# A change to a kernel

A Trainium2 kernel in raw Bass. Each change is traced through the code before it is run; then its result is given, and at the end why.

## The inputs

From the reference program:

~~~python
D_MODEL = 1024
BATCH = 1
SEQ = 512
DEPTH = 2
N_MIXERS = 2
N_MLA_LAYERS = (DEPTH + 1) // 2
N_DIFF_LAYERS = DEPTH // 2
MLA_NOPE = 128
MLA_ROPE = 64
MLA_V = 128
MLA_HEADS = D_MODEL // MLA_V
MLA_Q_LORA = 384
MLA_KV_LORA = 256
MLA_ROPE_THETA = 10000.0
DIFF_HEAD_DIM = 64
DIFF_HEADS = D_MODEL // (2 * DIFF_HEAD_DIM)
DIFF_ROT_DIM = DIFF_HEAD_DIM // 4
ROPE_THETA = 500000.0
D_FF = 4 * D_MODEL
Q_BLOCK = 128
DEEPNORM_ALPHA = (2 * DEPTH) ** 0.25
DEEPNORM_BETA = (8 * DEPTH) ** -0.25
LN_EPS = 1e-5
RMS_EPS = 1e-6
CHUNK = 64
FOX_HEADS = 8
FOX_HEAD_DIM = D_MODEL // FOX_HEADS
RET_HEADS = 4
RET_QK_DIM = D_MODEL // RET_HEADS
RET_V_DIM = 2 * D_MODEL // RET_HEADS
D_FF_2 = -(-8 * D_MODEL // (3 * 256)) * 256
ROPE_BASE = 10000.0
EPS = 1e-6
N_FOX_LAYERS = (DEPTH + 1) // 2
N_RET_LAYERS = DEPTH // 2
_drawn_inputs = setup_inputs
def setup_inputs(seed=0):
    out = dict(first_inputs(seed))
    for name, value in second_inputs(seed + 1).items():
        if name != "x":
            out[name + "_2"] = value
    return out
def setup_inputs(seed=0):
    import zlib
    import numpy as np
    out = dict(_drawn_inputs(seed))
    spreads = {}
    factors = {'mla_q_norm': 8.0,
     'mla_kv_norm': 8.0,
     'diff_lambda_q2': 8.0,
     'diff_subln': 5.651,
     'final_norm_2': 23.687,
     'norm_ffn_2': 2.692,
     'norm_mix_2': 2.89}
    for name, (base, spread) in spreads.items():
        noise = np.random.default_rng([zlib.crc32(name.encode()), seed]).standard_normal(out[name].shape)
        drawn = base * np.exp(spread * noise) if base else spread * noise
        out[name] = __import__('jax').numpy.asarray(drawn.astype(out[name].dtype))
    for name, factor in factors.items():
        out[name] = (out[name] * factor).astype(out[name].dtype)
    return out
~~~

## The kernel

This version passes the check below. Parts that the changes do not touch are left out, as marked.

~~~python
import math
from contextlib import ExitStack
import concourse.bass as bass
import numpy as np
from concourse import mybir
F32 = mybir.dt.float32
F32R = mybir.dt.float32r
I32 = mybir.dt.int32
ACT = mybir.ActivationFunctionType
ALU = mybir.AluOpType
AX = mybir.AxisListType.X
P = 128
T = 512
TT = T // P
D = 1024
KC = D // P
PAIRS = 4
NOPE, ROPE, MV = 128, 64, 128
# ... lines 19 to 24 left out
ALPHA = 4 ** 0.25
LN_EPS, RMS_EPS = 1e-5, 1e-6
LAMBDA_INIT = 0.8 - 0.6 * math.exp(-0.3)
MLA_SCALE = (NOPE + ROPE) ** -0.5
DIFF_SCALE = 64 ** -0.5
FOX_SCALE = 128 ** -0.5
RET_SCALE = RDK ** -0.5
# ... lines 32 to 35 left out
ROWS = {}
for _name, _n in (("ln_mix_g", 16), ("ln_mix_b", 16), ("ln_ffn_g", 16), ("ln_ffn_b", 16), ("norm_mix_2", 16),
                  ("norm_ffn_2", 16), ("mla_q_norm", 3), ("mla_kv_norm", 2), ("diff_subln", 1)):
    ROWS[_name] = (sum(n for _, n in ROWS.values()), _n)
NROWS = sum(n for _, n in ROWS.values())
# ... lines 41 to 45 left out
PACKED = {q: P * (q * (q + 1) // 2) for q in range(TT)}
# ... lines 47 to 67 left out
def plan():
# ... lines 69 to 71 left out
    def done(name, *parts):
# ... lines 73 to 157 left out
def after(names, by=1):
    return [UNITS[INDEX[n] + by][0] for n in names]
# ... lines 160 to 172 left out
    def upto(name, n):
        return sem(name), n + COUNTED.get(name, (name, 0))[1]
    m.sem, m.upto = sem, upto
# ... lines 176 to 181 left out
    m.x_tok = tok[:, :].rearrange("p (t d) -> p t d", t=TT)
# ... lines 183 to 191 left out
    m.rows = view(0, P)
# ... lines 193 to 195 left out
    m.tmp = view(7936, 1536, 3)
# ... lines 197 to 201 left out
    m.rb_q = view(9472, 512)
# ... lines 203 to 207 left out
    m.ident, m.causal, m.tri = (m.consts[:, P * n:P * n + P] for n in range(3))
# ... lines 209 to 225 left out
def weight(m, names, width, kc):
    s = slot(names)
    return tuple(w[:, s, 0:width].rearrange("p (k n) -> p k n", k=kc) for w in (m.w_hi, m.w_lo))
def sp_program(m, sp):
# ... lines 230 to 233 left out
    def load(names, parts, i=None):
        if INDEX[names[0]] >= 2:
            sp.wait_ge(*m.upto("w_lo_ready", along(i, [INDEX[n] - 1 for n in names])))
        for dst, src in parts:
            sp.dma_start(dst, src).then_inc(s(f"w_landed{slot(names)}"), 16)
    def cols(w, first, n):
        return w.rearrange("(k p) n -> p k n", p=P)[:, :, bass.ds(first, n)]
    def rows(w, first, n, c0=0, c1=D):
        return w.rearrange("(k p) n -> p k n", p=P)[:, bass.ds(first, n), c0:c1]
    def wide(names, w, firsts, i=None):
        load(names, [(raw(names, 0, 2048, KC), cols(w, along(i, firsts) if i is not None else firsts[0], 256))], i)
# ... lines 245 to 253 stand in the diff
                  (pe_cols[:, :, 128:256], cols(d["mla_w_dq"][0], 0, P))])
    for name, (at, n) in ROWS.items():
        v = d[name]
        v = v.rearrange("l (k p) -> (l k) p", p=P)
        sp.dma_start(m.rows[at:at + n, :], v).then_inc(s("rows_in"), 16)
    sp.dma_start(m.pos.bitcast(I32), d["positions"].broadcast_to([P, T])).then_inc(s("pos_in"), 16)
    wide(["cq"], d["mla_w_dq"][0], [P])
    def mla_pair(p):
        n = [f"mla.p{p}"]
        uq = raw(n, 0, 1152, 3)
        parts = [(uq[:, :, at:at + width], cols(d["mla_w_uq"][0], p * 2 * (NOPE + ROPE) + first, width)) for at, first, width in
                 ((0, 0, NOPE), (NOPE, NOPE + ROPE, NOPE), (2 * NOPE, NOPE, ROPE), (2 * NOPE + ROPE, 2 * NOPE + ROPE, ROPE))]
        load(n, parts + [(raw(n, 1152, 1024, 2), cols(d["mla_w_ukv"][0], p * 512, 512))])
    mla_pair(0)
    for n, x in enumerate(("q1", "k1", "q2", "k2")):
        sp.dma_start(m.lam_in[:, n, :], d[f"diff_lambda_{x}"].broadcast_to([P, 64])).then_inc(s("lam_in"), 16)
    sp.dma_start(m.wf[:, :, 0:8], cols(d["fox_w_in_2"][0], 3 * D, 8)).then_inc(s("wf_in"), 16)
    sp.dma_start(m.wf[:, :, 8:P], cols(d["fox_w_in_2"][0], 3 * D + 8 - P, P - 8)).then_inc(s("wf_in"), 16)
    sp.dma_start(m.b_f[:, :], d["fox_b_f_2"].broadcast_to([P, 8])).then_inc(s("wf_in"), 16)
# ... lines 273 to 308 left out
    def positions_again():
        sp.wait_ge(*m.upto("mla_rope_made", 2))
        sp.dma_start(m.pos.bitcast(I32), d["positions"].broadcast_to([P, T])).then_inc(s("pos_in"), 16)
# ... lines 312 to 317 left out
    sp.wait_ge(*m.upto("diff_acc", 8 * PAIRS))
    sp.dma_start(m.sel[0:8, :, :], d["c_sel"]).then_inc(s("sel_in"), 16)
    with sp.Fori(0, PAIRS - 1) as i:
        ps = range(1, PAIRS)
# ... lines 322 to 326 left out
    sp.wait_ge(*m.upto("fox_wf_lo", 1))
# ... lines 328 to 340 left out
    def ret_out(hs, i=None):
        for half in range(2):
            names = [f"ret.o{half}{h}" for h in hs]
            first = i * 4 if i is not None else 4 * hs[0]
            load(names, [(raw(names, 0, 2048, 4), rows(w_out, first, 4, 512 * half, 512 * half + 512))], i)
    load(["ret.q0"], [(raw(["ret.q0"], 0, 2048, KC), cols(w_in, 0, 256))])
    for name, first in (("k0", D), ("v00", 2 * D)):
        wide([f"ret.{name}"], w_in, [first])
    sp.wait_ge(*m.upto("ret_norm_sums", 1))
    sp.dma_start(m.ret_tables, d["c_ret"]).then_inc(s("ret_tables_in"), 16)
    for name, first in (("v10", 2 * D + 256), ("g00", 4 * D), ("g10", 4 * D + 256)):
# ... lines 352 to 357 left out
    for t in range(TT):
        sp.wait_ge(*m.upto("out_rows", 2 * (t + 1)))
        sp.dma_start(d["out"][0, t * P:(t + 1) * P, :], m.x_tok[:, t, :]).then_inc(s("out_stored"), 16)
    sp.wait_ge(*m.upto("out_stored", 16 * TT))
# ... lines 362 to 377 left out
def pe_weights(m, pe, names, i=None):
    pe.wait_ge(*m.upto("w_lo_ready", along(i, [INDEX[n] + 1 for n in names])))
def pe_features(m, pe, out, w, c0, x, kc, ready=None, done="blocks_done"):
    mm = m.nc.tensor.matmul
    for k in range(kc):
        if ready:
            ready(k)
        hi, lo = w[0][:, k, c0:c0 + P], w[1][:, k, c0:c0 + P]
        mm(out, hi, x[0][:, k, :], start=k == 0, stop=False)
        mm(out, hi, x[1][:, k, :], start=False, stop=False)
        last = mm(out, lo, x[0][:, k, :], start=False, stop=k == kc - 1)
    last.then_inc(m.sem(done), 1)
# ... lines 390 to 395 left out
        last = mm(out, lo, w[0][:, k, c0:c0 + n], start=False, stop=k == kc - 1)
    return last
def pe_first_blocks(m, pe, t, blocks):
    mm = m.nc.tensor.matmul
    for k in range(KC):
        pe.wait_ge(*m.upto(f"{t}_h_hi", k + 1))
        for out, w, c0 in blocks:
            mm(out, w[0][:, k, c0:c0 + P], m.h_hi[:, k, :], start=k == 0, stop=False)
            mm(out, w[1][:, k, c0:c0 + P], m.h_hi[:, k, :], start=False, stop=False)
    for k in range(KC):
        pe.wait_ge(*m.upto(f"{t}_h_lo", k + 1))
        for out, w, c0 in blocks:
            last = mm(out, w[0][:, k, c0:c0 + P], m.h_lo[:, k, :], start=False, stop=k == KC - 1)
            if k == KC - 1:
                last.then_inc(m.sem("blocks_done"), 1)
def pe_sums(m, squares, out):
    for t in range(TT):
        for n, sq in enumerate(squares):
# ... lines 414 to 418 left out
        last = m.nc.tensor.matmul(out[:, t * P:(t + 1) * P], m.ones[:, :], m.diag[:, t, :], start=True, stop=True)
    return last
def h_ready(m, pe, t):
    def ready(k):
        pe.wait_ge(*m.upto(f"{t}_h_hi", k + 1))
        pe.wait_ge(*m.upto(f"{t}_h_lo", k + 1))
    return ready
def pe_start(m, pe):
# ... lines 427 to 448 stand in the diff
        pe_sums(m, [m.sq[:, j, :] for j in range(first, first + count)], b[n][:, 0:TT]).then_inc(s("lat_sums"), 1)
    for n in range(2):
        pe.wait_ge(*m.upto("lat_diag", TT * (n + 1)))
        pe_spread(m, b[n]).then_inc(s("lat_spread"), 1)
def pe_turn(m, pe, t, c):
    s, b, nc = m.sem, m.bank, m.nc
    pe.wait_ge(*m.upto(f"{t}_probs", c(4, 4)))
    for kbs in ((0,), (1, 3), (2,)):
        for kb in kbs:
            bank, at = TURN_AT[kb]
            for q in range(kb, TT):
                src = m.probs[:, PACKED[q] + kb * P:PACKED[q] + kb * P + P]
                last = nc.tensor.transpose(b[bank][:, at + (q - kb) * P:at + (q - kb) * P + P], src, m.ident)
# ... lines 462 to 467 left out
        last = nc.tensor.matmul(out[:, kb * P:T], m.v[:, kb, j * P:(j + 1) * P], m.turned[:, TURNED[kb]:TURNED[kb] + w],
                                start=n == 0, stop=n == 3, skip_group_check=True)
    last.then_inc(s(f"{t}_values"), 1)
def pe_pairs(m, pe, t):
    s, b, mm = m.sem, m.bank, m.nc.tensor.matmul
    u0, u1, o_bank = b[5], b[6], b[7]
    h = (m.h_hi, m.h_lo)
    q_lat, kv_lat = (m.act_hi[:, 2:5, :], m.act_lo[:, 2:5, :]), (m.act_hi[:, 0:2, :], m.act_lo[:, 0:2, :])
    heads_out = (m.act_hi[:, 5:7, :], m.act_lo[:, 5:7, :])
    def step(i, ps, project, attend):
        first = ps[0] == 0
        def left(sem, per, more):
            pe.wait_ge(*m.upto(f"{t}_{sem}", along(i, [per * p + more for p in ps])))
        def left_before(sem, per, more):
            pe.wait_ge(*m.upto(f"{t}_{sem}", along(i, [per * (p - 1) + more for p in ps])))
# ... lines 483 to 485 left out
        def per_head(j, back=1):
            def c(per, more):
                return along(i, [per * (2 * (p - back) + j) + more for p in ps])
            return c
        def unit(x):
            return [f"mla.p{p}" if t == "mla" else f"{t}.{x}{p}" for p in ps]
        def parts(x):
# ... lines 493 to 501 stand in the diff
            pe_weights(m, pe, unit("k"))
            pe_first_blocks(m, pe, t, [(u0[:, :], weight(m, unit("q"), 2048, KC), 0), (u1[:, :], weight(m, unit("k"), 2048, KC), 0)])
        def queries(j):
            if first:
                pass
            elif j == 1:
                left("q_in", 2, 1)
            elif ps[0] == 1:
                left_before("v_in", TT, TT)
            elif ps[0] > 1:
                output_added(5)
            if t == "mla":
                if j == 0:
                    pe_weights(m, pe, unit("q"), i)
                pe_features(m, pe, q_bank[j][:, :], parts("q"), j * NOPE, q_lat, 3)
            else:
                if j == 0:
                    pe_weights(m, pe, unit("q"), i)
                pe_features(m, pe, q_bank[j][:, :], weight(m, unit("q"), 2048, KC), j * P, h, KC)
        def keys(j):
            if first:
                pass
            elif j == 1:
                left("k_in", 2, 1)
            elif ps[0] == 1:
                left_before("v_in", TT, TT)
            elif ps[0] > 1:
                output_added(6)
            if t == "mla":
                pe_features(m, pe, k_bank[j][:, :], parts("k"), j * (NOPE + MV), kv_lat, 2)
            else:
                if j == 0:
# ... lines 534 to 549 stand in the diff
                w = tuple(a.rearrange("p k (j n) -> p k j n", j=2)[:, :, :, NOPE:NOPE + MV] for a in parts("k"))
                for k in range(2):
                    hi, lo = (a[:, k, tile * P:(tile + 1) * P] for a in kv_lat)
                    mm(out, hi, w[0][:, k], start=k == 0, stop=False)
                    mm(out, hi, w[1][:, k], start=False, stop=False)
                    last = mm(out, lo, w[0][:, k], start=False, stop=k == 1)
            else:
                last = pe_tokens(m, pe, out, weight(m, unit("v"), 2048, KC), h, KC, tile)
# ... lines 558 to 567 stand in the diff
                out = b[bank][:, at:at + w]
                if t == "diff":
                    half = slice(64 * n, 64 * n + 64)
                    if (n, bank) == (1, 2):
                        pe.wait_ge(*m.upto("diff_scores", per_head(j, back)(2 * TT, nth)))
                    mm(out, m.q[half, j, tile], m.k[half, j, 0:w], start=True, stop=True).then_inc(s("diff_scores"), 1)
                    continue
                last = mm(out, m.q[:, j, tile], m.k[:, j, 0:w], start=True, stop=t != "mla")
                if t == "mla":
                    half = slice(ROPE * j, ROPE * j + ROPE)
                    last = mm(out, m.q_pe[half, tile], m.k_pe[half, 0:w], start=False, stop=True)
                last.then_inc(s(f"{t}_scores"), 1)
        def attention(j):
            c = per_head(j)
            pe_turn(m, pe, t, c)
            if j == 1:
# ... lines 584 to 589 stand in the diff
            if t == "diff" and attend:
                pe.wait_ge(*m.upto("diff_o_sq", per_head(j)(1, 1)))
                pe_sums(m, [m.tmp[:, 1, :]], o_bank[:, 0:TT]).then_inc(s("diff_sub_sums"), 1)
        def head_spread(j):
            if t == "diff" and attend:
                pe.wait_ge(*m.upto("diff_sub_diag", per_head(j)(TT, TT)))
                pe_spread(m, o_bank).then_inc(s("diff_sub_spread"), 1)
        def output():
            names = [f"{t}.o{p - 1}" for p in ps]
            pe_weights(m, pe, names, i)
            if project:
                left("v_in", TT, TT)
            left_before("o_lo", 2, 2)
            banks = output_banks(t)
            for n in range(KC):
                if n >= len(banks):
                    left_before("acc", KC, n - len(banks) + 1)
                pe_features(m, pe, b[banks[n % len(banks)]][:, :], weight(m, names, 2048, 2), n * P, heads_out, 2)
        gates = pe_fox_gates(m, pe) if t == "fox" and first else [lambda: None] * 5
        if first and t != "mla":
            queries_and_keys()
        elif project:
            queries(0), keys(0)
        if attend:
            attention(0), scores(1)
        if project:
            queries(1), gates[0]()
        head_sums(0)
        if project:
# ... lines 619 to 626 stand in the diff
        if project:
            values(0)
        head_sums(1)
        if project:
            values(1), gates[2](), values(2)
# ... lines 632 to 639 stand in the diff
        pe.wait_ge(*m.upto("lat_lo", 5))
    step(None, [0], True, False)
    step(None, [1], True, True)
    with pe.Fori(0, PAIRS - 2) as i:
        step(i, list(range(2, PAIRS)), True, True)
    step(None, [PAIRS], False, True)
def pe_fox_gates(m, pe):
    s, b, mm, nc = m.sem, m.bank, m.nc.tensor.matmul, m.nc
    def norm_sums_and_logits():
        pe_norm_sums(m, pe, "fox", b[4])
        pe.wait_ge(*m.upto("fox_wf_lo", 1))
        pe_features(m, pe, b[2][:, :], (m.wf_hi, m.wf_lo), 0, (m.h_hi, m.h_lo), KC, done="fox_logits")
# ... lines 652 to 684 left out
        last = m.nc.tensor.matmul(b[1][:, :], m.ones[:, :], m.sq[:, k, :], start=k == 0, stop=k == KC - 1)
# ... lines 686 to 717 left out
def pe_swiglu(m, pe, t):
    s, b = m.sem, m.bank
    h = (m.h_hi, m.h_lo)
    def wide(x, gs, i, j):
        first = x == "g" and gs[0] == 0 and j == 0
        names = [f"{t}.{x}{g}" for g in gs]
        if j == 0:
            pe_weights(m, pe, names, i)
        if gs[0]:
            pe.wait_ge(*m.upto(f"{t}_{x}_in", along(i, [2 * g + j - 1 for g in gs])))
        pe_features(m, pe, b[j + 2 * (x == "u")][:, :], weight(m, names, 2048, KC), j * P, h, KC, h_ready(m, pe, t) if first else None)
# ... lines 729 to 768 left out
def pe_retention(m, pe):
    s, b, mm, nc = m.sem, m.bank, m.nc.tensor.matmul, m.nc
    h = (m.h_hi, m.h_lo)
    def step(i, hs, project, attend):
        first = hs[0] == 0
        def left(sem, per, more):
            pe.wait_ge(*m.upto(f"ret_{sem}", along(i, [per * x + more for x in hs])))
        def left_before(sem, per, more):
            pe.wait_ge(*m.upto(f"ret_{sem}", along(i, [per * (x - 1) + more for x in hs])))
# ... lines 778 to 787 left out
        def tokens(x, half):
            names = [f"ret.{x}{half}{n}" for n in hs]
            pe_weights(m, pe, names, i)
            for t in range(TT):
# ... lines 792 to 802 left out
                pe_tokens(m, pe, b[(0, 1, 6, 7)[t]][:, 0:256], weight(m, names, 2048, KC), h, KC, t).then_inc(s("blocks_done"), 1)
        def scores():
            left_before("k_roped", 1, 1)
            for kb in (0, 1, 3, 2):
                bank, at = TURN_AT[kb]
                if kb == 2 and hs[0] > 1:
                    pe.wait_ge(*m.upto("ret_acc", along(i, [KC * (n - 2) + 5 for n in hs])))
                for j in range(2):
                    last = mm(b[2 + bank][:, at:at + T - kb * P], m.k[:, j, kb * P:(kb + 1) * P], m.q[:, j, kb * P:T],
                              start=j == 0, stop=j == 1)
                last.then_inc(s("ret_scores"), 1)
# ... lines 814 to 889 left out
def act_split(m, act, names, i=None):
    n0, sl = INDEX[names[0]], slot(names)
    width = SLOT if names[0].startswith("mla.p") else 2048
    act.wait_ge(*m.upto(f"w_landed{sl}", along(i, [LANDED[INDEX[n]] for n in names])))
    if n0 >= 2:
        act.wait_ge(*m.upto("blocks_done", along(i, [UNIT_DONE[UNITS[INDEX[n] - 2][0]] for n in names])))
    m.nc.scalar.activation(m.w_hi[:, sl, 0:width], m.w_raw[:, sl, 0:width], ACT.Copy).then_inc(m.sem("w_hi_ready"), 1)
def act_rope(m, act, t, steps):
    s, run = m.sem, m.nc.scalar.activation
# ... lines 899 to 901 left out
    run(m.rope_sin[:, :], m.ang, ACT.Sin, scale=m.rope_cols[:, c + 1:c + 2]).then_inc(s(f"{t}_rope_made"), 1)
    run(m.turns, m.ang, ACT.Abs).then_inc(s(f"{t}_rope_abs"), 1)
    act.wait_ge(*m.upto(f"{t}_rope_abs", 1))
    run(m.rope_cos[:, :], m.turns, ACT.Sin, scale=-1.0, bias=m.eps[:, 2:3]).then_inc(s(f"{t}_rope_made"), 1)
# ... lines 906 to 917 stand in the diff
    act_split(m, act, ["cq"])
    def latent(n, bank, name, part, gain, at):
        act.wait_ge(*m.upto("blocks_done", BLOCK[name, part]))
        if n == 0:
            act.wait_ge(*m.upto("cols_in", 1))
        run(m.act_hi[:, n, :], bank[:, :], ACT.Copy, scale=col(m, gain, at)).then_inc(s("lat_hi"), 1)
        run(m.sq[:, n, :], bank[:, :], ACT.Square).then_inc(s("lat_sq"), 1)
    latent(0, b[0], "kv", 0, "mla_kv_norm", 0)
    latent(1, b[1], "kv", 1, "mla_kv_norm", 1)
    latent(2, b[3], "pe", 1, "mla_q_norm", 0)
    act_split(m, act, ["mla.p0"])
    latent(3, b[4], "cq", 0, "mla_q_norm", 1)
    latent(4, b[5], "cq", 1, "mla_q_norm", 2)
    for n, width in enumerate((KVL, QL)):
# ... lines 932 to 934 left out
    for n, (bank, rows) in enumerate(((b[0], m.rb[:, :]), (b[1], m.rb_q))):
        act.wait_ge(*m.upto("lat_spread", n + 1))
        run(rows, bank[:, :], ACT.Copy).then_inc(s("lat_rows"), 1)
def act_std(m, act, t, bank):
    s, run = m.sem, m.nc.scalar.activation
    act.wait_ge(*m.upto(f"{t}_norm_sums", 1))
    run(m.std[:, 0:TT], bank[:, 0:TT], ACT.Sqrt, scale=1 / D, bias=m.eps[:, 1:2]).then_inc(s(f"{t}_norm_std"), 1)
def act_rows(m, act, t, bank):
    act.wait_ge(*m.upto(f"{t}_norm_spread", 1))
    m.nc.scalar.activation(m.rb[:, :], bank[:, :], ACT.Copy).then_inc(m.sem(f"{t}_norm_in"), 1)
def act_input(m, act, t, done, count, gain, row):
    s, run = m.sem, m.nc.scalar.activation
    for k in range(KC):
        act.wait_ge(*m.upto(done, count + k + 1))
        run(m.h_hi[:, k, :], m.x[:, k, :], ACT.Copy, scale=col(m, gain, KC * row + k)).then_inc(s(f"{t}_h_hi"), 1)
        run(m.sq[:, k, :], m.x[:, k, :], ACT.Square).then_inc(s(f"{t}_sq"), 1)
def act_layernorm(m, act, t, to, shift, row, second):
    s, run = m.sem, m.nc.scalar.activation
# ... lines 953 to 956 left out
    if to == "fox":
        act.wait_ge(*m.upto("wf_in", 48))
        run(m.wf_hi, m.wf[:, :, :], ACT.Copy).then_inc(s("fox_wf_hi"), 1)
    act.wait_ge(*m.upto(f"{t}_sums", 1))
    run(m.rb[:, :], m.bank[1][:, :], ACT.Sqrt, scale=1 / D, bias=m.eps[:, 0:1]).then_inc(s(f"{t}_std"), 1)
    for k in range(KC):
# ... lines 963 to 968 left out
        run(m.h_hi[:, k, :], m.x[:, k, :], ACT.Copy, scale=col(m, "norm_mix_2", k)).then_inc(s("fox_h_hi"), 1)
def act_pairs(m, act, t):
    s, b, run = m.sem, m.bank, m.nc.scalar.activation
    u0, u1, o_bank = b[5], b[6], b[7]
    def step(i, ps, project, attend):
        last = {p: (f"{t}.o{p - 1}" if p else f"{t}.v0" if t != "mla" else "mla.p0") for p in ps}
        def per_head(j, back=1):
# ... lines 976 to 978 left out
        def exps(j, back=1):
            c = per_head(j, back)
            maps = 2 if t == "diff" else 1
            for q, n, bank, at, end in score_tiles(t):
                w = (q + 1) * P
                out = (m.probs, m.probs2)[n][:, PACKED[q]:PACKED[q] + w]
                src = out if t == "fox" else b[bank][:, at:at + w]
# ... lines 986 to 988 left out
        def turned(j):
            for n, w in enumerate((512, 512, 256)):
                act.wait_ge(*m.upto(f"{t}_turned", per_head(j)(3, n + 1)))
                run(m.turned[:, 512 * n:512 * n + w], b[n][:, 0:w], ACT.Copy).then_inc(s(f"{t}_turned_in"), 1)
        def head_out(j):
            act.wait_ge(*m.upto(f"{t}_values", per_head(j)(1, 1)))
            if t == "diff":
                run(m.tmp[:, 0, :], o_bank[:, :], ACT.Copy).then_inc(s("diff_o_raw"), 1)
                run(m.tmp[:, 1, :], o_bank[:, :], ACT.Square).then_inc(s("diff_o_sq"), 1)
            else:
                run(m.act_hi[:, 5 + j, :], o_bank[:, :], ACT.Copy).then_inc(s(f"{t}_o_hi"), 1)
        def head_std(j):
            if t == "diff" and attend:
                act.wait_ge(*m.upto("diff_sub_sums", per_head(j)(1, 1)))
                run(m.std[:, 0:TT], o_bank[:, 0:TT], ACT.Sqrt, scale=1 / 128, bias=m.eps[:, 1:2]).then_inc(s("diff_sub_std"), 1)
        def head_hi(j):
            if t == "diff" and attend:
                act.wait_ge(*m.upto("diff_o_taken", per_head(j)(1, 1)))
# ... lines 1007 to 1022 stand in the diff
            turned(0), head_out(0), exps(1)
        head_std(0)
        if project and t != "mla" and not (t == "fox" and ps[0] == 0):
            split([f"{t}.v{p}" for p in ps])
        head_hi(0)
        if attend:
            turned(1), head_out(1)
        if project and t != "mla" and not (t == "fox" and ps[0] == 0):
            split([f"{t}.o{p - 1}" for p in ps] if attend else [f"{t}.q1"])
        if project:
            values([0, 1])
        head_std(1)
        if project:
            values([2])
        head_hi(1)
        if project:
# ... lines 1039 to 1054 stand in the diff
        step(i, list(range(2, PAIRS)), True, True)
    step(None, [PAIRS], False, True)
def act_fox_gates(m, act, split_v, split_q):
    s, b, run = m.sem, m.bank, m.nc.scalar.activation
# ... lines 1059 to 1061 left out
    run(m.c_rows[0:8, :], b[2][0:8, :], ACT.Copy).then_inc(s("fox_logit_rows"), 1)
# ... lines 1063 to 1067 left out
    run(e, e, ACT.Exp, scale=-1.0).then_inc(s("fox_gate_steps"), 1)
# ... lines 1069 to 1072 left out
    run(m.c_rows[0:8, :], b[0][0:8, :], ACT.Copy, scale=-1.0).then_inc(s("fox_c_rows"), 1)
def act_fox_sums(m, act):
    s = m.sem
    for n in range(8):
        act.wait_ge(*m.upto("fox_c_spread", n + 1))
        m.nc.scalar.activation(m.neg_c[:, n, :], m.bank[4 + 3 * (n % 2)][:, :], ACT.Copy).then_inc(s("fox_neg_c"), 1)
def act_relu_mlp(m, act, t):
    s, b, run = m.sem, m.bank, m.nc.scalar.activation
# ... lines 1081 to 1104 left out
def act_swiglu(m, act, t, last):
    s, b, run = m.sem, m.bank, m.nc.scalar.activation
# ... lines 1107 to 1114 left out
    def up(gs, i=None):
        act_split(m, act, after([f"{t}.u{g}" for g in gs]), i)
        for j in range(2):
            act.wait_ge(*m.upto(f"{t}_prod", along(i, [2 * g + j + 1 for g in gs])))
            run(m.act_hi[:, 2 * (gs[0] % 2) + j, :], m.prod[:, j, :], ACT.Copy).then_inc(s(f"{t}_a_hi"), 1)
# ... lines 1120 to 1130 left out
def act_retention(m, act):
    s, b, run = m.sem, m.bank, m.nc.scalar.activation
    def step(i, hs, project, attend):
        def left_before(sem, per, more):
            act.wait_ge(*m.upto(f"ret_{sem}", along(i, [per * (x - 1) + more for x in hs])))
        def split(names):
            act_split(m, act, names, i)
# ... lines 1138 to 1152 left out
        if attend:
            for c in range(4):
                left_before("turned", 4, c + 1)
                run(m.act_hi[:, c, :], b[2 + c][:, :], ACT.Copy).then_inc(s("ret_o_hi"), 1)
        if project:
            for x in "vg":
                for half in range(2):
# ... lines 1160 to 1164 left out
                    for t in range(TT):
                        act.wait_ge(*m.upto("blocks_done", block_done(i, names, t)))
                        out = (m.rv if x == "v" else m.rg)[:, t, 256 * half:256 * half + 256]
                        run(out, b[(0, 1, 6, 7)[t]][:, 0:256], ACT.Copy if x == "v" else ACT.Silu, scale=m.rcol[:, t:t + 1])\
                            .then_inc(s(f"ret_{x}_in"), 1)
# ... lines 1170 to 1177 left out
def act_end(m, act):
    s, b, run = m.sem, m.bank, m.nc.scalar.activation
# ... lines 1180 to 1183 left out
    run(m.std[:, 0:TT], m.row_sum[:, 0:TT], ACT.Sqrt, scale=1 / D, bias=m.eps[:, 1:2]).then_inc(s("out_std"), 1)
# ... lines 1185 to 1191 left out
    run = m.nc.scalar.activation
# ... lines 1193 to 1209 left out
def dve_rope(m, dve, t, n_in):
# ... lines 1211 to 1213 left out
    def done(ins):
# ... lines 1215 to 1225 left out
        done(v.scalar_tensor_tensor(out=m.ang, in0=m.turns, scalar=-part, in1=m.ang, op0=ALU.mult, op1=ALU.add))
    done(v.tensor_scalar(m.ang, m.ang, -3.1415925, 3.1415925, ALU.max, ALU.min))
def dve_rstd(m, dve, t, count=1, per=1):
# ... lines 1229 to 1231 left out
    for k in range(TT):
        v.tensor_scalar(m.diag[:, k, :], m.ident, m.rcol[:, k:k + 1], None, ALU.mult).then_inc(s(f"{t}_diag"), 1)
def dve_rotate(m, dve, out, src, swapped, turned, sem_steps, before):
    s, v = m.sem, m.nc.vector
    for n in range(4):
        v.tensor_copy(swapped[32 * n:32 * n + 32, :], src[32 * (n ^ 1):32 * (n ^ 1) + 32, :]).then_inc(s(sem_steps), 1)
    v.tensor_tensor(turned, src, m.rope_cos[:, :], ALU.mult).then_inc(s(sem_steps), 1)
    dve.wait_ge(*m.upto(sem_steps, before(4)))
    v.tensor_tensor(swapped, swapped, m.rope_sin[:, :], ALU.mult).then_inc(s(sem_steps), 1)
    dve.wait_ge(*m.upto(sem_steps, before(6)))
    return v.tensor_tensor(out, turned, swapped, ALU.add)
def dve_start(m, dve):
    s, b, v = m.sem, m.bank, m.nc.vector
    v.memset(m.ones[:, :], 1.0).then_inc(s("set_up"), 1)
    v.memset(m.mean_w[:, :], 1.0 / D).then_inc(s("set_up"), 1)
# ... lines 1247 to 1253 stand in the diff
        dve.wait_ge(*m.upto("lat_sq", n + 1))
        v.scalar_tensor_tensor(out=m.act_lo[:, n, :], in0=bank[:, :], scalar=col(m, gain, at), in1=m.act_hi[:, n, :].bitcast(F32),
                               op0=ALU.mult, op1=ALU.subtract).then_inc(s("lat_lo"), 1)
    latent(0, b[0], "mla_kv_norm", 0)
# ... lines 1258 to 1260 left out
    dve_rotate(m, dve, m.k_pe, b[2][:, :], m.tmp[:, 0, :], m.tmp[:, 1, :], "k_pe_steps", lambda n: n).then_inc(s("k_pe_in"), 1)
# ... lines 1262 to 1264 left out
    for n in range(2):
# ... lines 1266 to 1271 left out
        for k in range(TT):
            v.tensor_scalar(m.diag[:, k, :], m.ident, m.rcol[:, at + k:at + k + 1], None, ALU.mult).then_inc(s("lat_diag"), 1)
# ... lines 1274 to 1279 left out
def dve_sum_chunk(m, dve, t, done, count, k):
    s, v = m.sem, m.nc.vector
    dve.wait_ge(*m.upto(done, count + k + 1))
# ... lines 1283 to 1287 left out
def dve_layernorm(m, dve, t, to, gain, shift, row):
# ... lines 1289 to 1299 left out
    for k in range(KC):
        v.scalar_tensor_tensor(out=m.x[:, k, :], in0=m.x[:, k, :], scalar=col(m, gain, KC * row + k), in1=m.rb[:, :],
                               op0=ALU.mult, op1=ALU.mult).then_inc(s(f"{t}_scaled"), 1)
# ... lines 1303 to 1314 left out
def dve_input_low(m, dve, t, gain, row, k):
    s, v = m.sem, m.nc.vector
    dve.wait_ge(*m.upto(f"{t}_h_hi", k + 1))
    v.scalar_tensor_tensor(out=m.h_lo[:, k, :], in0=m.x[:, k, :], scalar=col(m, gain, KC * row + k),
                           in1=m.h_hi[:, k, :].bitcast(F32), op0=ALU.mult, op1=ALU.subtract).then_inc(s(f"{t}_h_lo"), 1)
# ... lines 1320 to 1338 left out
def dve_pairs(m, dve, t, then):
    s, b, v = m.sem, m.bank, m.nc.vector
    u0, u1, o_bank = b[5], b[6], b[7]
    def step(i, ps, project, attend):
        def per_head(j, back=1):
# ... lines 1344 to 1349 left out
        def maxima(j, back=1):
            c = per_head(j, back)
            for nth, (q, n, bank, at, end) in enumerate(score_tiles(t)):
                w = (q + 1) * P
                dve.wait_ge(*m.upto(f"{t}_scores", c(TT * maps, end)))
                if t == "fox":
# ... lines 1356 to 1358 left out
                    src = m.probs[:, PACKED[q]:PACKED[q] + w]
# ... lines 1360 to 1362 left out
                else:
                    src = b[bank][:, at:at + w]
# ... lines 1365 to 1367 left out
                v.tensor_reduce(m.neg_max[:, maps * q + n:maps * q + n + 1], src, AX, ALU.max, negate=True).then_inc(s(f"{t}_neg_max"), 1)
        def normalize(j, back=1, nths=range(TT)):
            c = per_head(j, back)
            for nth in nths:
# ... lines 1372 to 1378 left out
                if t == "diff":
                    second = m.probs2[:, PACKED[q]:PACKED[q] + w]
                    v.tensor_scalar(second, second, rec[:, 1:2], m.lam[:, 5:6], ALU.mult, ALU.mult).then_inc(s("diff_second"), 1)
                    dve.wait_ge(*m.upto("diff_second", c(TT, nth + 1)))
                    v.scalar_tensor_tensor(out=out, in0=out, scalar=rec[:, 0:1], in1=second, op0=ALU.mult, op1=ALU.add).then_inc(s("diff_probs"), 1)
                else:
                    v.tensor_scalar(out, out, rec, None, ALU.mult).then_inc(s(f"{t}_probs"), 1)
        def take(x, j):
# ... lines 1387 to 1391 left out
            if t == "diff":
                n = [2 * p + j for p in ps]
                scale = DIFF_SCALE if x == "q" else 1.0
                swapped, turned = (m.rtmp[:, 2 * (x == "k") + e, :] for e in range(2))
                if ps[0] or j:
                    dve.wait_ge(*m.upto(f"diff_{x}_in", along(i, n)))
                steps = f"diff_{x}_steps"
                v.scalar_tensor_tensor(out=turned, in0=bank[:, :], scalar=scale, in1=m.rope_cos[:, :], op0=ALU.mult, op1=ALU.mult).then_inc(s(steps), 1)
                v.stream_shuffle(swapped, bank[:, :], ROT_SWAP).then_inc(s(steps), 1)
                dve.wait_ge(*m.upto(steps, along(i, [3 * a + 2 for a in n])))
                v.scalar_tensor_tensor(out=swapped, in0=swapped, scalar=scale, in1=m.rope_sin[:, :], op0=ALU.mult, op1=ALU.mult).then_inc(s(steps), 1)
                dve.wait_ge(*m.upto(steps, along(i, [3 * a + 3 for a in n])))
                v.tensor_tensor(out[:, j, :], turned, swapped, ALU.add).then_inc(s(f"diff_{x}_in"), 1)
                return
            rows = m.rb_q if t == "mla" and x == "q" else m.rb[:, :]
            scale = 1.0 if x == "k" else MLA_SCALE if t == "mla" else FOX_SCALE
            v.scalar_tensor_tensor(out=out[:, j, :], in0=bank[:, :], scalar=scale, in1=rows, op0=ALU.mult, op1=ALU.mult)\
                .then_inc(s(f"{t}_{x}_in"), 1)
        def take_rotated():
# ... lines 1411 to 1417 stand in the diff
                       lambda n: along(i, [6 * p + n for p in ps])).then_inc(s("mla_pe_in"), 1)
        def head_low(j):
            dve.wait_ge(*m.upto(f"{t}_o_hi", per_head(j)(1, 1)))
            src = m.tmp[:, 2, :] if t == "diff" else o_bank[:, :]
            v.tensor_tensor(m.act_lo[:, 5 + j, :], src, m.act_hi[:, 5 + j, :].bitcast(F32), ALU.subtract).then_inc(s(f"{t}_o_lo"), 1)
        def head_rstd(j):
            if t == "diff" and attend:
                dve.wait_ge(*m.upto("diff_sub_std", per_head(j)(1, 1)))
                dve_rstd(m, dve, "diff_sub", per_head(j)(1, 1))
        def head_norm(j):
            dve.wait_ge(*m.upto("diff_sub_spread", per_head(j)(1, 1)))
            dve.wait_ge(*m.upto("diff_o_raw", per_head(j)(1, 1)))
            v.scalar_tensor_tensor(out=m.tmp[:, 2, :], in0=m.tmp[:, 0, :], scalar=m.lam[:, 6:7], in1=o_bank[:, :],
                                   op0=ALU.mult, op1=ALU.mult).then_inc(s("diff_o_taken"), 1)
            head_low(j)
        if t == "fox" and ps[0] == 0:
            dve_fox_gates(m, dve, take)
        if t == "mla" and ps[0] == 0:
# ... lines 1436 to 1441 stand in the diff
            maxima(1), normalize(1)
        head_rstd(0)
        if project and not (t == "fox" and ps[0] == 0):
# ... lines 1445 to 1451 stand in the diff
                head_norm(0)
            if t != "diff":
                head_low(1)
        if project and t == "diff":
            take("k", 1)
        head_rstd(1)
        if attend and t == "diff":
# ... lines 1459 to 1461 left out
        if project:
            maxima(0, back=0)
        if project and not attend:
            normalize(0, back=0)
        if attend:
            banks = output_banks(t)
# ... lines 1468 to 1482 left out
def dve_fox_gates(m, dve, take):
# ... lines 1484 to 1486 left out
    for t in range(TT):
        v.scalar_tensor_tensor(out=m.gate_f[:, 0, t, :], in0=b[2][:, 8 * t:8 * t + 8], scalar=m.rcol[:, t:t + 1], in1=m.b_f[:, :],
                               op0=ALU.mult, op1=ALU.add).then_inc(s("fox_z"), 1)
# ... lines 1490 to 1496 left out
    v.tensor_tensor(e, e, rec, ALU.mult).then_inc(s("fox_log1p"), 1)
# ... lines 1498 to 1507 left out
def dve_lambda(m, dve):
# ... lines 1509 to 1515 left out
    v.tensor_scalar(m.lam[:, 6:7], col(m, "diff_subln", 0), 1.0 - LAMBDA_INIT, None, ALU.mult).then_inc(s("lam_steps"), 1)
# ... lines 1517 to 1519 left out
    v.tensor_scalar(m.lam[:, 5:6], m.lam[:, 4:5], LAMBDA_INIT, -1.0, ALU.add, ALU.mult).then_inc(s("lam_steps"), 1)
    dve.wait_ge(*m.upto("lam_steps", 3))
def dve_relu_mlp(m, dve, t, norm, then):
    s, b, v = m.sem, m.bank, m.nc.vector
    def up(gs, i=None):
        for j in range(2):
            dve.wait_ge(*m.upto(f"{t}_relu", along(i, [2 * g + j + 1 for g in gs])))
            v.tensor_tensor(m.square[:, j, :], m.relu[:, j, :], m.relu[:, j, :], ALU.mult).then_inc(s(f"{t}_squared"), 1)
# ... lines 1528 to 1549 left out
def dve_swiglu(m, dve, t, then):
    s, b, v = m.sem, m.bank, m.nc.vector
    def gate(gs, i=None):
# ... lines 1553 to 1555 left out
        for j in range(2):
# ... lines 1557 to 1559 left out
            v.tensor_tensor(m.gate[:, j, :], b[j][:, :], m.rb[:, :], ALU.mult).then_inc(s(f"{t}_g_in"), 1)
    def up(gs, i=None):
        at = 2 * (gs[0] % 2)
        for j in range(2):
            dve.wait_ge(*m.upto("blocks_done", block_done(i, [f"{t}.u{g}" for g in gs], j)))
            v.tensor_tensor(m.up[:, j, :], b[2 + j][:, :], m.rb[:, :], ALU.mult).then_inc(s(f"{t}_u_in"), 1)
# ... lines 1566 to 1587 left out
def dve_retention(m, dve, then):
    s, b, v = m.sem, m.bank, m.nc.vector
    def step(i, hs, project, attend):
        def left_before(sem, per, more):
            dve.wait_ge(*m.upto(f"ret_{sem}", along(i, [per * (x - 1) + more for x in hs])))
        def take(x):
            out, scale = (m.q, 1.0) if x == "q" else (m.k, RET_SCALE)
# ... lines 1595 to 1718 left out
    mla = 10000.0 ** (-np.arange(0, ROPE, 2) / ROPE)
# ... lines 1720 to 1748 left out
~~~

## The check

Each version is built for the chip and then run in the instruction-level simulator with its race detector on. The run must end, and the outputs must be finite and agree with the reference within bounds. A version can fail by a data race, a semaphore race, a deadlock, NaN or inf, wrong values, a read of memory that it has not written, or a refusal by the build. The simulator fills memory that was never written with NaN and refuses most reads of bytes that still belong to an earlier tile. The race detector takes semaphore waits and drains, with what follows from them, as order. Queue order serves between TensorE's matmuls and transposes, except in the row-tile case below; on another engine it does not order a compute instruction's write after an earlier compute instruction's read, whatever the distance. It also counts as data races, when nothing orders them, two engines on one PSUM bank and 32-partition quadrant, reads included; two matmuls from different row tiles of one tiling mode into one bank and quadrant; and two Pool instructions in which different Q7 cores both read or both write the same 16 partitions, the cores being counted from each operand's start partition. A wait on an engine's compute instruction covers its earlier compute instructions. Most reads of SBUF or PSUM bytes last written under another tensor's name are refused, padding included.

## Change 1, to the kernel above

~~~diff
--- before.py
+++ after.py
@@ -245,9 +245,9 @@
     def tall(names, w, firsts, i=None):
         load(names, [(raw(names, 0, 2048, 2), rows(w, along(i, firsts) if i is not None else firsts[0], 2))], i)
     sp.dma_start(m.consts[:, :], d["c_square"]).then_inc(s("consts_in"), 16)
+    wide(["kv"], d["mla_w_dkv"][0], [0])
     for t in range(TT):
-        sp.dma_start(m.x_tok[:, t, :], d["x"][0, t * P:(t + 1) * P, :]).then_inc(s("x_in"), 16)
-    wide(["kv"], d["mla_w_dkv"][0], [0])
+        sp.dma_start(m.x_tok[:, t, :], d["x"][0, t * P:(t + 1) * P, :]).then_inc(s(f"x{t}_in"), 16)
     pe_cols = m.w_raw[:, slot(["pe"]), 0:2048].rearrange("p (k n) -> p k n", k=KC)
     load(["pe"], [(pe_cols[:, :, 0:64], cols(d["mla_w_dkv"][0], KVL, ROPE)),
                   (pe_cols[:, :, 64:128], cols(d["mla_w_dkv"][0], KVL, ROPE)),
@@ -427,22 +427,22 @@
     s, b, nc = m.sem, m.bank, m.nc
     h = (m.h_hi, m.h_lo)
     pe.wait_ge(*m.upto("consts_in", 16))
-    pe.wait_ge(*m.upto("x_in", 16 * TT))
-    for k in range(KC):
-        for t in range(TT):
+    for t in range(TT):
+        pe.wait_ge(*m.upto(f"x{t}_in", 16))
+        for k in range(KC):
             last = nc.tensor.transpose(b[k][:, t * P:(t + 1) * P], m.x_tok[:, t, k * P:(k + 1) * P], m.ident)
-        last.then_inc(s("x_turned"), 1)
-    ready = h_ready(m, pe, "mla")
-    for n, name in enumerate(("kv", "pe", "cq")):
+            if t == TT - 1:
+                last.then_inc(s("x_turned"), 1)
+    pe_weights(m, pe, ["kv"])
+    pe.wait_ge(*m.upto("x_scaled", 2))
+    pe_first_blocks(m, pe, "mla", [(b[j][:, :], weight(m, ["kv"], 2048, KC), j * P) for j in range(2)])
+    pe.wait_ge(*m.upto("rows_in", 16 * len(ROWS)))
+    pe.wait_ge(*m.upto("x_scaled", KC))
+    nc.tensor.transpose(b[7][:, 0:NROWS], m.rows[0:NROWS, :], m.ident[0:NROWS, 0:NROWS]).then_inc(s("cols_turned"), 1)
+    for n, name in enumerate(("pe", "cq")):
         pe_weights(m, pe, [name])
         for j in range(2):
-            k = 2 * n + j
-            pe.wait_ge(*m.upto("mla_h_lo", k + 1))
-            pe_features(m, pe, b[k][:, :], weight(m, [name], 2048, KC), j * P, h, KC, ready if k == 0 else None)
-            if k == 0:
-                pe.wait_ge(*m.upto("rows_in", 16 * len(ROWS)))
-                pe.wait_ge(*m.upto("mla_h_lo", KC))
-                nc.tensor.transpose(b[7][:, 0:NROWS], m.rows[0:NROWS, :], m.ident[0:NROWS, 0:NROWS]).then_inc(s("cols_turned"), 1)
+            pe_features(m, pe, b[2 + 2 * n + j][:, :], weight(m, [name], 2048, KC), j * P, h, KC)
     pe.wait_ge(*m.upto("set_up", 2))
     for n, (first, count) in enumerate(((0, 2), (2, 3))):
         pe.wait_ge(*m.upto("lat_lo", first + count))
@@ -493,9 +493,9 @@
             sl = slot(unit(x))
             at, n, k = (0, 1152, 3) if x == "q" else (1152, 1024, 2)
             return tuple(w[:, sl, at:at + n].rearrange("p (k n) -> p k n", k=k) for w in (m.w_hi, m.w_lo))
-        q_bank, k_bank, v_bank = (u0, u0), (u1, u1), (u0, u1)
+        q_bank, k_bank, v_bank, rotated_bank = (u0, u0), (u1, u1), (u0, u1), u0
         if first and t == "mla":
-            q_bank, k_bank = (u0, b[4]), (u1, o_bank)
+            q_bank, k_bank, v_bank, rotated_bank = (u0, b[4]), (u1, o_bank), (b[2], b[3]), b[1]
         elif first:
             q_bank, k_bank, v_bank = (u0, b[0]), (u1, b[1]), (o_bank, u1)
         def queries_and_keys():
@@ -534,16 +534,17 @@
                     pe_weights(m, pe, unit("k"), i)
                 pe_features(m, pe, k_bank[j][:, :], weight(m, unit("k"), 2048, KC), j * P, h, KC)
         def rotated_queries():
-            left("q_in", 2, 1 if first else 2)
-            pe_features(m, pe, u0[:, :], parts("q"), 2 * NOPE, q_lat, 3)
+            if first:
+                pe.wait_ge(*m.upto("lat_rows", 2))
+            else:
+                left("q_in", 2, 2)
+            pe_features(m, pe, rotated_bank[:, :], parts("q"), 2 * NOPE, q_lat, 3)
         def values(tile):
             if tile == 0 and t != "mla":
                 pe_weights(m, pe, unit("v"), i)
-            if tile == 0 and t == "mla":
-                left("pe_in", 1, 1)
-            elif tile == 0 and not first:
-                left("q_in", 2, 2)
-            elif tile == 2:
+            if tile == 0 and not first:
+                left("pe_in", 1, 1) if t == "mla" else left("q_in", 2, 2)
+            elif tile == 2 and not (first and t == "mla"):
                 left("k_in", 2, 1 if first else 2)
             out = v_bank[tile // 2][:, 256 * (tile % 2):256 * (tile % 2) + 256]
             if t == "mla":
@@ -558,10 +559,13 @@
             last.then_inc(s("blocks_done"), 1)
         def scores(j, back=1):
             ready = left_before if back else left
-            ready("q_in", 2, 2 if first else j + 1)
-            ready("k_in", 2, 2 if first else j + 1)
+            second = first and t != "mla"
+            ready("q_in", 2, 2 if second else j + 1)
+            ready("k_in", 2, 2 if second else j + 1)
             if t == "mla":
                 ready("pe_in", 1, 1)
+            if t == "mla" and first:
+                left("v_in", TT, TT)
             for nth, (q, n, bank, at, _) in enumerate(score_tiles(t)):
                 w = (q + 1) * P
                 tile = slice(q * P, (q + 1) * P)
@@ -584,6 +588,8 @@
                 pe.wait_ge(*m.upto("diff_o_taken" if t == "diff" else f"{t}_o_lo", c(1, 0)))
             elif ps[0] > 1:
                 output_added(7)
+            else:
+                left_before("k_in", 2, 2)
             left_before("v_in", TT, TT)
             pe_values(m, pe, t, c, j, o_bank)
         def head_sums(j):
@@ -619,8 +625,6 @@
             keys(1), gates[1]()
             if t == "mla":
                 rotated_queries()
-                if first:
-                    scores(0, back=0)
         head_spread(0)
         if attend:
             attention(1)
@@ -632,8 +636,7 @@
         head_spread(1)
         if project:
             values(3), gates[3](), gates[4]()
-            if not (first and t == "mla"):
-                scores(0, back=0)
+            scores(0, back=0)
         if attend:
             output()
     if t == "mla":
@@ -906,12 +909,17 @@
 def act_start(m, act):
     s, b, run = m.sem, m.bank, m.nc.scalar.activation
     act_split(m, act, ["kv"])
+    def residual(k):
+        act.wait_ge(*m.upto("mla_h_lo", k + 1))
+        run(m.x[:, k, :], b[k][:, :], ACT.Copy, scale=ALPHA).then_inc(s("x_scaled"), 1)
     for k in range(KC):
         act.wait_ge(*m.upto("x_turned", k + 1))
         run(m.h_hi[:, k, :], b[k][:, :], ACT.Copy).then_inc(s("mla_h_hi"), 1)
-        run(m.x[:, k, :], b[k][:, :], ACT.Copy, scale=ALPHA).then_inc(s("x_scaled"), 1)
-        if k == 3:
-            act_split(m, act, ["pe"])
+        if k >= 4:
+            residual(k - 4)
+    act_split(m, act, ["pe"])
+    for k in range(4, KC):
+        residual(k)
     act.wait_ge(*m.upto("cols_turned", 1))
     run(m.cols[:, :], b[7][:, 0:NROWS], ACT.Copy).then_inc(s("cols_in"), 1)
     act_rope(m, act, "mla", ROPE_STEPS)
@@ -1007,16 +1015,19 @@
                 run(m.act_hi[:, 5 + j, :], m.tmp[:, 2, :], ACT.Copy).then_inc(s("diff_o_hi"), 1)
         def values(tiles):
             names = [f"mla.p{p}" if t == "mla" else f"{t}.v{p}" for p in ps]
+            banks = (u0, u1) if ps[0] else (b[2], b[3]) if t == "mla" else (o_bank, u1)
             for tile in tiles:
                 part = tile | 1
                 act.wait_ge(*m.upto("blocks_done", block_done(i, names, f"v{part}" if t == "mla" else part)))
-                src = (o_bank if ps[0] == 0 and t != "mla" else u0, u1)[tile // 2][:, 256 * (tile % 2):256 * (tile % 2) + 256]
+                src = banks[tile // 2][:, 256 * (tile % 2):256 * (tile % 2) + 256]
                 scale = 1.0 if t == "diff" else m.rcol[:, tile:tile + 1]
                 run(m.v[:, tile, :], src, ACT.Copy, scale=scale).then_inc(s(f"{t}_v_in"), 1)
         def split(names):
             act_split(m, act, names, i)
         if t == "mla" and attend:
             split([f"mla.o{p - 1}" for p in ps] if project else after(["mla.o3"]))
+        if t == "mla" and project and not attend:
+            split(["mla.p1"])
         if t == "fox" and ps[0] == 0:
             act_fox_gates(m, act, lambda: split(["fox.v0"]), lambda: split(["fox.q1"]))
         if attend:
@@ -1039,16 +1050,15 @@
             values([3])
             if t == "fox" and ps[0] == 0:
                 act_fox_sums(m, act)
+            if t != "mla" and not attend:
+                split([f"{t}.k1"])
             exps(0, back=0)
-            if t == "mla":
+            if t == "mla" and attend:
                 split([f"mla.p{p + 1}" if p < PAIRS - 1 else f"mla.o{p}" for p in ps])
-            else:
+            elif attend:
                 done = [last[p] for p in ps]
-                if attend:
-                    split(after(done, 1))
-                    split(after(done, 2))
-                else:
-                    split([f"{t}.k1"])
+                split(after(done, 1))
+                split(after(done, 2))
     step(None, [0], True, False)
     step(None, [1], True, True)
     with act.Fori(0, PAIRS - 2) as i:
@@ -1247,7 +1257,7 @@
     for n, value in enumerate((LN_EPS, RMS_EPS, math.pi / 2)):
         v.memset(m.eps[:, n:n + 1], value).then_inc(s("set_up"), 1)
     for k in range(KC):
-        dve.wait_ge(*m.upto("x_scaled", k + 1))
+        dve.wait_ge(*m.upto("mla_h_hi", k + 1))
         v.tensor_tensor(m.h_lo[:, k, :], b[k][:, :], m.h_hi[:, k, :].bitcast(F32), ALU.subtract).then_inc(s("mla_h_lo"), 1)
     dve_rope(m, dve, "mla", 1)
     def latent(n, bank, gain, at):
@@ -1411,7 +1421,8 @@
             dve.wait_ge(*m.upto("blocks_done", block_done(i, unit("q"), "pe")))
             if ps[0]:
                 dve.wait_ge(*m.upto("mla_pe_in", along(i, ps)))
-            v.scalar_tensor_tensor(out=m.tmp[:, 2, :], in0=u0[:, :], scalar=MLA_SCALE, in1=m.rb_q, op0=ALU.mult, op1=ALU.mult)\
+            src = u0 if ps[0] else b[1]
+            v.scalar_tensor_tensor(out=m.tmp[:, 2, :], in0=src[:, :], scalar=MLA_SCALE, in1=m.rb_q, op0=ALU.mult, op1=ALU.mult)\
                 .then_inc(s("mla_pe_scaled"), 1)
             dve.wait_ge(*m.upto("mla_pe_scaled", along(i, [p + 1 for p in ps])))
             dve_rotate(m, dve, m.q_pe, m.tmp[:, 2, :], m.tmp[:, 0, :], m.tmp[:, 1, :], "mla_pe_steps",
@@ -1436,6 +1447,8 @@
             dve.wait_ge(*m.upto("lat_rows", 2))
         if project and not (t == "fox" and ps[0] == 0):
             take("q", 0), take("k", 0)
+        if t == "mla" and not attend:
+            take_rotated()
         if attend:
             if t != "diff":
                 head_low(0)
@@ -1445,7 +1458,7 @@
             take("q", 1)
             if t != "diff":
                 take("k", 1)
-        if project and t == "mla":
+        if project and attend and t == "mla":
             take_rotated()
         if attend:
             if t == "diff":
~~~

### Trace

1. Hunks in order.
   - SP: the `kv` load moves ahead of the four `x_tok` DMAs, and `x_in` becomes `x0_in`..`x3_in`.
   - `pe_start`: transposes run t outer, k inner; kv goes through `pe_first_blocks` into b0/b1; the rows transpose into b7 follows; pe/cq go to b2..b5.
   - `pe_pairs`: for mla step 0, rotated queries go to b1 and values to b2/b3. Waits change in `rotated_queries`, `values` and `scores`; `attention` gains a `k_in` wait; `scores(0, back=0)` comes after `values(3)`.
   - ACT: `residual(k)` lags and waits on `mla_h_lo`; value banks change; `mla.p1` and `k1` splits move earlier.
   - DVE: h_lo waits on `mla_h_hi`; step 0 takes the rotated queries before q1/k1, from b1.

2. x loads. Each `x{t}_in` gets one DMA, +16, and PE waits 16 before reading `x_tok[:, t]`. No two DMAs share a count. kv has INDEX 0, so `load` does not wait. Three more semaphore names are used. The core has 256 semaphores, of which some are reserved; how `m.sem` hands them out is left out, so the total cannot be formed.

3. Transposes. For t=0..2 nothing is incremented. At t=3, k=0 gives `x_turned` 1, and k=7 gives 8. Matmuls complete in program order, so `x_turned` k+1 means all four column blocks of b[k] have landed, and PE next writes b[k+1]. ACT may read b[k].

4. Do ACT and DVE meet in one bank? ACT copies b[0] to h_hi (`mla_h_hi` 1). DVE waits 1, reads b[0] and gives `mla_h_lo` 1. ACT `residual(0)` waits for that at k=4 and gives `x_scaled` 1. Middle trip: at k=6 ACT reads b6, then `residual(2)` after `mla_h_lo` 3. Last: residual 7 waits `mla_h_lo` 8, which needs only `mla_h_hi` 8, already issued. Each bank has a strict ACT, DVE, ACT chain, and no cycle arises.

5. May PE overwrite b0/b1? `x_scaled` 2 means residuals 0 and 1 read after DVE had read both. `pe_first_blocks` starts each bank once at k=0 and keeps one group per bank. It reads h_hi[k] after k+1 and h_lo[k] after k+1. `blocks_done` rises by one for kv part 0, then for part 1, as before.

6. The b7 transpose waits `x_scaled` 8, hence residual 7, the last reader. `rows_in` is 9*16=144. Residuals 4..7 come after `act_split(["pe"])`. Could that block? INDEX 1 has no `blocks_done` wait, and the pe DMAs precede the rows DMAs without waits. The pe features write b2..b5 after `x_scaled` 8, and `h` was fully awaited in `pe_first_blocks`. cq's split needs kv's blocks, which PE finishes beforehand. No hang.

7. Step 0, first blocks: q0 to b5, k0 to b6, q1 to b4, k1 to b7. b4/b5 were latents, released by `lat_lo` 5; b7 was read before `cols_in`, which ACT's latents follow. Rotated to b1: b1 held the q_lat spread. ACT reads it for `lat_rows` 2, and that is exactly what PE waits for. DVE source and PE target are both b[1].

8. Values now have no wait in mla step 0. What last used b2 and b3? b2 fed `dve_rotate(... m.k_pe, b[2] ...)`; b3 fed latent 2. PE has waited `lat_lo` 5 and `lat_diag` 8. The diag writes follow the rotation in DVE's queue, and a wait on an instruction covers earlier ones. ACT's read of b3 precedes `lat_sq`, on which `lat_lo` depends. Both banks are free. ACT reads `(b[2], b[3])` after the odd tile, matching PE; for fox/diff step 0 it is still `(o_bank, u1)`, and u0/u1 later.

9. Scores(0) in mla step 0 wait `q_in` 1, `k_in` 1, `pe_in` 1, `v_in` 4. DVE order is q0, k0, rotated, q1, k1. m.q[:,0], m.k[:,0] and q_pe are therefore written. Overwritten banks: b0 (`lat_rows` 1), b1 (`pe_in`), b2/b3 (`v_in` 4) are released. What of b4, whose q1 may still be unread by DVE? This would conflict if mla's score tiles used b4. `score_tiles` is left out. The diff test `(n, bank) == (1, 2)` shows map 1 sharing bank 2 with map 0: 1280 columns per map is 2.5 banks, so a single map need not reach b4. The mla output banks are also unseen, but output comes after scores(1), which waited `q_in` 2. Nothing printed puts a single map in b4.

10. Circular wait? ACT reaches `values([3])` before `exps(0, back=0)`, so `v_in` 4 does not depend on scores. ACT first does `split(["mla.p1"])`: INDEX 4, waiting for cq's blocks (done) and its DMA, which waits `w_lo_ready` 3. None needs p0's values. Splits stay in order kv, pe, cq, p0, p1, o0.

11. DVE's early `take_rotated` waits for the pe block, produced after `lat_rows` 2 only; PE waits for no q1/k1 read there. tmp 0/1 were used by the k_pe rotation. Is that reuse ordered on DVE, where queue order does not serve a write after a read? Its wait on `lat_rows` 2 depends through PE's spread on `lat_diag`, later than that rotation. Closed. `not attend` and `project and attend` make it run once per projecting step, and never in the last.

12. Step 1, b5/b6: they now hold step 0's q0/k0, not values. scores(0) had waited `q_in` 1 and `k_in` 1 earlier on PE, so overwriting is safe. b7: attention(0) writes values over k1's bank; the new `left_before("k_in", 2, 2)` at p=1 is 2, exactly k1's read. For p=2,3 and the tail, `output_added(7)` still serves. scores(1) waits `q_in` 2, `k_in` 2; b4 is free by then.

13. The `k1` split before exps for diff/fox: its two-units-back wait appears to be v0, whose four blocks `values([3])` has already awaited. The fox sums still come before it. With attend the two `after` splits are unchanged. SP lines near those loads are left out; no printed wait there depends on exps.

14. Weighing. No printed line yields a race or cycle. The riskiest new access is the mla step 0 score write while b1..b3 have just been reused; `pe_in` 1 and `left("v_in", TT, TT)` close it, with the b4 question resting on the hidden tile table. Second comes the hidden semaphore count. The forecast is a pass, with a PSUM race as the leading alternative.

Verdict before the run: it passes the check (chance of passing: 82 in 100).

### Result

The version passed the check.

## Why change 1 passed

A near version failed with a semaphore race:

~~~text
SemaphoreRace: PE (I-2456) waits for semaphore $102 x_in >= 16, which can be met by SP (I-54) (incremented it to 16) and also by SP (I-57) (incremented it to 64): on hardware the wait may pass after either.
~~~

From that version to this one:

~~~diff
--- before.py
+++ after.py
@@ -248,5 +248,5 @@
     wide(["kv"], d["mla_w_dkv"][0], [0])
     for t in range(TT):
-        sp.dma_start(m.x_tok[:, t, :], d["x"][0, t * P:(t + 1) * P, :]).then_inc(s("x_in"), 16)
+        sp.dma_start(m.x_tok[:, t, :], d["x"][0, t * P:(t + 1) * P, :]).then_inc(s(f"x{t}_in"), 16)
     pe_cols = m.w_raw[:, slot(["pe"]), 0:2048].rearrange("p (k n) -> p k n", k=KC)
     load(["pe"], [(pe_cols[:, :, 0:64], cols(d["mla_w_dkv"][0], KVL, ROPE)),
@@ -429,5 +429,5 @@
     pe.wait_ge(*m.upto("consts_in", 16))
     for t in range(TT):
-        pe.wait_ge(*m.upto("x_in", 16 * (t + 1)))
+        pe.wait_ge(*m.upto(f"x{t}_in", 16))
         for k in range(KC):
             last = nc.tensor.transpose(b[k][:, t * P:(t + 1) * P], m.x_tok[:, t, k * P:(k + 1) * P], m.ident)
~~~

The place most easily broken is the input load. The transposes now start as soon as one `x_tok` block lands, while the other three DMAs may still be in flight.

The near version kept one semaphore for all four and waited for `16 * (t + 1)`. Its message shows the first such wait, `x_in >= 16`, being met by I-54, which took the count to 16, and by I-57, which took it to 64. The DMA page gives the reason: up to 16 engines finish independently, so partial completions of later DMAs can fill an earlier count. PE could then transpose a block that has not fully landed. The kernel before the change was safe, because its single wait for `16 * TT` = 64 needs every increment.

Here `then_inc(s(f"x{t}_in"), 16)` gives each load its own semaphore, and `pe.wait_ge(*m.upto(f"x{t}_in", 16))` needs that DMA's full 16. The rule comes from the message and from the DMA page.

The early bank reuse holds as well. `x_scaled` 2 guards b0 and b1, `lat_rows` 2 guards b1 for the rotated queries, and `left("v_in", TT, TT)` releases b2 and b3 before the scores.

The trace in hindsight. The forecast was right. Step 2 decided the point on which the near version failed: "No two DMAs share a count". It stated this from the names and did not explain why counts of 16, 32 and 48 on one semaphore would fail. Steps 3 to 8 and 12 close the bank reuse with the right waits.

Step 9 rested on the unseen `score_tiles`, steps 10 and 13 on the unseen unit order of `plan`, and step 2 left the semaphore total open. The pass settles the b4 doubt and the semaphore count for the build and simulator; a chip run is not run.

To carry over. When a change replaces one wait for the total of several in-flight DMAs with waits after each one, check that each DMA has its own semaphore, or that its increment is ordered after the earlier wait or after the increments which that wait counts, since otherwise partial counts on a shared one do not show which transfer has landed.
